# A change to a kernel

A Trainium2 kernel in raw Bass. Each change is traced through the code before it is run; then its result is given, and at the end why.

## The inputs

From the reference program:

~~~python
D_MODEL = 1024
BATCH = 1
SEQ = 512
DEPTH = 1
DEC_BATCH = 8
DEC_SEQ = 4
PAST_LEN = 4096
PAGE_SIZE = 128
N_META = 16
D_CONV = D_MODEL // 2
CONV_W = 31
N_HEADS = 8
HEAD_DIM = 64
D_ATTN = N_HEADS * HEAD_DIM
IDX_HEADS = 8
IDX_DIM = 64
TOP_K_MAX = 256
N_BUCKETS = 32
MAX_EXACT = N_BUCKETS // 2
REL_MAX_DIST = 128
D_FF = 2816
FFN_CONV_W = 3
Q_BLOCK = 64
EPS = 1e-6
ATTN_SCALE = HEAD_DIM ** -0.5
IDX_SCALE = (IDX_HEADS * IDX_DIM) ** -0.5
N_IN = 2 * D_CONV + 3 * D_ATTN + IDX_HEADS * IDX_DIM + IDX_DIM + IDX_HEADS + 2 * D_MODEL
kernel_name = 'hybrid_conformer_dsa_convffn_step'
_drawn_inputs = setup_inputs
def setup_inputs(seed: int = 0) -> dict:
    key = jax.random.key(seed)
    ks = jax.random.split(key, 32)
    n_pages = PAST_LEN // PAGE_SIZE
    n_used = DEC_BATCH * n_pages
    n_pool = n_used + n_used // 4
    def nrm(k, shape, s):
        return jax.random.normal(k, shape, jnp.float32) * s
    return {
        'x_prompt': nrm(ks[0], (BATCH, SEQ, D_MODEL), 1.0),
        'x_sample': nrm(ks[1], (DEC_BATCH, DEC_SEQ, D_MODEL), 1.0),
        'cache_k': nrm(ks[2], (DEPTH, n_pool, PAGE_SIZE, N_HEADS, HEAD_DIM), 1.0),
        'cache_v': nrm(ks[3], (DEPTH, n_pool, PAGE_SIZE, N_HEADS, HEAD_DIM), 1.0),
        'cache_idx_k': nrm(ks[4], (DEPTH, n_pool, PAGE_SIZE, IDX_DIM), 1.0),
        'page_table': jax.random.permutation(ks[5], n_pool)[:n_used].reshape(DEC_BATCH, n_pages).astype(jnp.int32),
        'state_conv': nrm(ks[6], (DEPTH, DEC_BATCH, CONV_W - 1, D_CONV), 0.5),
        'state_ffn_conv': nrm(ks[7], (DEPTH, DEC_BATCH, FFN_CONV_W - 1, D_FF), 1.0),
        'meta_tokens': nrm(ks[8], (N_META, D_MODEL), 1.0),
        'g_attn_norm': 1.0 + nrm(ks[9], (DEPTH, D_MODEL), 0.02),
        'w_in': nrm(ks[10], (DEPTH, D_MODEL, N_IN), D_MODEL ** -0.5),
        'conv_w': nrm(ks[11], (DEPTH, CONV_W, D_CONV), CONV_W ** -0.5),
        'conv_b': nrm(ks[12], (DEPTH, D_CONV), 0.02),
        'conv_ln_g': 1.0 + nrm(ks[13], (DEPTH, D_CONV), 0.02),
        'conv_ln_b': nrm(ks[14], (DEPTH, D_CONV), 0.02),
        'w_a_out': nrm(ks[15], (DEPTH, D_CONV, D_MODEL), D_CONV ** -0.5),
        'q_norm_g': 1.0 + nrm(ks[16], (DEPTH, HEAD_DIM), 0.02),
        'k_norm_g': 1.0 + nrm(ks[17], (DEPTH, HEAD_DIM), 0.02),
        'rel_bias': nrm(ks[18], (N_BUCKETS, N_HEADS), 0.5),
        'w_b_out': nrm(ks[19], (DEPTH, D_ATTN, D_MODEL), D_ATTN ** -0.5),
        'w_o': nrm(ks[20], (DEPTH, D_MODEL, D_MODEL), D_MODEL ** -0.5),
        'g_ffn_norm': 1.0 + nrm(ks[21], (DEPTH, D_MODEL), 0.02),
        'w_up': nrm(ks[22], (DEPTH, D_MODEL, 2 * D_FF), D_MODEL ** -0.5),
        'ffn_conv_w': nrm(ks[23], (DEPTH, FFN_CONV_W, D_FF), FFN_CONV_W ** -0.5),
        'ffn_conv_b': nrm(ks[24], (DEPTH, D_FF), 0.02),
        'w_down': nrm(ks[25], (DEPTH, D_FF, D_MODEL), D_FF ** -0.5),
    }
def setup_inputs(seed=0):
    import zlib
    import numpy as np
    out = dict(_drawn_inputs(seed))
    spreads = {}
    factors = {'conv_b': 4.132,
     'conv_ln_g': 6.946,
     'conv_ln_b': 8.0,
     'q_norm_g': 8.0,
     'k_norm_g': 8.15,
     'g_ffn_norm': 2.707,
     'ffn_conv_b': 5.733,
     'rel_bias': 3.137}
    for name, (base, spread) in spreads.items():
        noise = np.random.default_rng([zlib.crc32(name.encode()), seed]).standard_normal(out[name].shape)
        drawn = base * np.exp(spread * noise) if base else spread * noise
        out[name] = __import__('jax').numpy.asarray(drawn.astype(out[name].dtype))
    for name, factor in factors.items():
        out[name] = (out[name] * factor).astype(out[name].dtype)
    return out
~~~

## The kernel

This version passes the check below. Parts that the changes do not touch are left out, as marked.

~~~python
from contextlib import ExitStack
import numpy as np
import concourse.bass as bass
from concourse import mybir
F32 = mybir.dt.float32
F32R = mybir.dt.float32r
F16 = mybir.dt.float16
I32 = mybir.dt.int32
U32 = mybir.dt.uint32
ALU = mybir.AluOpType
ACT = mybir.ActivationFunctionType
AX = mybir.AxisListType
D_MODEL, SEQ, DEC_BATCH, DEC_SEQ = 1024, 512, 8, 4
PAST_LEN, PAGE_SIZE, N_META = 4096, 128, 16
D_CONV, CONV_W, N_HEADS, HEAD_DIM = 512, 31, 8, 64
IDX_DIM, TOP_K, N_BUCKETS, REL_MAX_DIST = 64, 256, 32, 128
D_FF, FFN_CONV_W, EPS = 2816, 3, 1e-6
ATTN_SCALE = HEAD_DIM ** -0.5
IDX_SCALE = (N_HEADS * IDX_DIM) ** -0.5
NS = DEC_BATCH * DEC_SEQ
NPR = SEQ + N_META
T = NS + NPR
HALF = T // 2
P = 128
NT = -(-T // P)
ROWS = [min(P, T - P * r) for r in range(NT)]
KM = D_MODEL // P
KC = D_CONV // P
# ... lines 29 to 36 left out
REACH = 480
TOEP = REACH + P
# ... lines 39 to 48 left out
def _pack_layout():
    at = 0
# ... lines 51 to 62 left out
def shape_constants():
# ... lines 64 to 99 left out
    toep = np.zeros((N_BUCKETS + 1, TOEP + P - 1), np.float32)
# ... lines 101 to 111 left out
    def __call__(self, instruction, sem=None, free=False):
# ... lines 113 to 126 left out
def build_in(nc, IN, OUT, ctx):
# ... lines 128 to 132 left out
    def region(nbytes):
        at = top[0]
# ... lines 135 to 149 left out
    LONG = region(17920 + 10240 + 11232 + 33600)
# ... lines 151 to 153 left out
    SEL = region(4 * T * 4)
# ... lines 155 to 173 left out
    ident, ones = C("ident"), C("ones")
# ... lines 175 to 181 left out
    qT, kT = q("qT", [P, KC, T]), q("kT", [P, KC, T])
# ... lines 183 to 193 left out
    toep_hot, toep_row = q("toep_hot", [N_BUCKETS + 1, TOEP + P - 1]), q("toep_row", [N_HEADS, TOEP + P - 1])
# ... lines 195 to 198 left out
    qis = q("qis", [P, DEC_BATCH, 2, NS])
    wB = q("wB", [P, DEC_BATCH, N_HEADS * DEC_SEQ])
    q = Place(ATT, 33600)
    gluT = q("gluT", [P, KC, GLU_T])
    hT = q("hT", [P, KC, T])
    sig = q("sig", [P, T])
    stn = q("stn", [120, 2, 512])
# ... lines 206 to 212 stand in the diff
    m1 = q("m1", [P, KM, T])
    sgb = Place(SGB, KM * T * 4)("sgb", [P, KM, T])
    x2T = Place(SGB, KM * T * 4)("x2T", [P, KM, T])
    q = Place(M1, 2 * KM * T * 4)
    q = Place(SGB, KM * T * 4)
    scoreT = q("scoreT", [P, NS, JT])
    ta, tb, tc = q("ta", [P, NS * JT]), q("tb", [P, NS * JT]), q("tc", [P, NS * JT])
    sel = Place(SEL, 4 * T * 4)("sel", [P, 4, T])
    compared = Place(IDX, 11232)("compared", [P, NT - 1, T])
    TAPS_A = 16
    diag_w = [nc.alloc_sbuf_tensor_at(f"diag_w{i}", [P, TAPS_A - i, P], F32, offset=SA + 8448 + TAPS_A * P * 4 * i) for i in range(2)]
    tapped = [nc.alloc_sbuf_tensor_at(f"tapped{i}", [P, T], F32, offset=at) for i, at in enumerate((SA + 8448 + CONV_W * P * 4, IDX + (NT - 1) * T * 4))]
# ... lines 225 to 233 left out
    qdup = nc.alloc_sbuf_tensor_at("qdup", [NS, N_HEADS, 2, IDX_DIM], F32, offset=q.at)
# ... lines 235 to 257 left out
    for i in range(3):
        at = LONG + 16384 * i
# ... lines 260 to 296 left out
    mxs, sums, rinv, posS, eqtot = st(248, 2), st(250, 2), st(252, 2), st(254), st(255)
# ... lines 298 to 302 left out
    UB = nc.alloc_psum_tensor("UB", [P, 2, 512], F32)
# ... lines 304 to 322 left out
    def fview(buf, i):
        k, n, _ = fblocks[i]
# ... lines 325 to 330 left out
    products += [("ga", n) for n in range(4, KM)] + [("cv", c) for c in range(2)] + [(k, n) for k in ("gb", "ya") for n in range(KM)]
    products += [("at", a) for a in range(NT * N_HEADS)]
# ... lines 333 to 342 left out
    for key in products:
        if key[0] not in ("at", "cv", "ua", "ub", "dn"):
# ... lines 345 to 348 left out
    for i in range(len(blocks)):
        loads_at.append((loads_at[i - 2] if i >= 2 else 0) + 16 * len(blocks[i][3]))
    g_ready, g_freed = sem("g_ready"), [sem("g_freed0"), sem("g_freed1")]
    s_pack, s_rows, s_misc = sem("s_pack"), sem("s_rows"), sem("s_misc")
    s_x = [sem(f"s_x{r}") for r in range(NT)]
    s_out = sem("s_out")
    s_y = [sem("s_y0"), sem("s_y1")]
    names = """cols_ready cols_done toep_ready toep_done toep_scr toep_loaded x_sq x_scaled x_trans xn_done qk_nat
# ... lines 357 to 369 stand in the diff
    s_qb = [sem(f"s_qb{i}") for i in range(4)]
    s_ksel = [sem(f"s_ksel{i}") for i in range(4)]
    s_vsel = [sem(f"s_vsel{i}") for i in range(4)]
    scr_q = scratch("scr_q", [NS, 512])
    scr_row = scratch("scr_row", [DEC_BATCH, 4 * TOP_K], I32)
    scr_tok = scratch("scr_tok", [DEC_BATCH, 4 * TOP_K])
    scr_toep = scratch("scr_toep", [N_HEADS, TOEP + P - 1])
# ... lines 377 to 389 left out
    def att_tile(r):
        t0, n = tiles(r)
        first = max(t0, NS)
        return first, t0 + n - first, t0 + n - NS, REACH - (first - NS)
# ... lines 394 to 401 left out
    def ready(eng, key):
        eng.wait_ge(g_ready, turn[key] + 1)
    def freed(eng, key):
        eng.wait_ge(g_freed[turn[key] % 2], turn[key] // 2 + 1)
    def bank(key):
        return G[turn[key] % 2], (g_freed[turn[key] % 2], turn[key] // 2 + 1)
# ... lines 408 to 413 left out
    COMPARE = 32
# ... lines 415 to 446 left out
    def conv_done(eng):
        eng.wait_ge(S["pool_tap"], CONV_W - 1)
        eng.wait_ge(S["dve_tap"], CONV_W)
# ... lines 450 to 453 left out
    def _(sp):
# ... lines 455 to 459 left out
        for dst, src in ((rows_norm[0:1, :], IN["g_attn_norm"]), (rows_norm[1:2, :], IN["g_ffn_norm"]),
                         (rows_conv[0:CONV_W, :], IN["conv_w"][0]), (rows_conv[31:32, :], IN["conv_b"]),
                         (rows_conv[32:33, :], IN["conv_ln_g"]), (rows_conv[33:34, :], IN["conv_ln_b"]),
                         (rows_ffn[0:FFN_CONV_W, :], IN["ffn_conv_w"][0]), (rows_ffn[3:4, :], IN["ffn_conv_b"]),
                         (toep_hot[:, :], IN["c_toep"]), (relb[0:N_BUCKETS, :], IN["rel_bias"])):
# ... lines 465 to 474 left out
        for i, (name, k, n, parts) in enumerate(blocks):
# ... lines 476 to 478 left out
            if name == "yb":
                conv_done(sp)
                sp.wait_ge(S["prompt_mask"], NT - 1)
# ... lines 482 to 490 left out
            if name == "wo0":
                sp.wait_ge(S["new_used"], 2)
            if name == "wo1":
                sp.wait_ge(S["at_o"], NT * N_HEADS)
                for r in range(NT):
                    for p0, m, src in x_rows(r):
                        sp.dma_start(xres[p0:p0 + m, r, :], src).then_inc(S["xres_loaded"], 16)
                ready(sp, ("yb", 0))
                sp.dma_start(fstn[:, :], IN["state_ffn_conv"][0].rearrange("b e c -> (b e) c")).then_inc(S["fst_loaded"], 16)
# ... lines 500 to 504 left out
        for i, (k, n, parts) in enumerate(fblocks):
# ... lines 506 to 509 left out
            elif i >= NF + 3:
                sp.wait_ge(S["dn_half"], (i - 3 - NF) // 2 + 1)
# ... lines 512 to 514 left out
    def _(pe):
        def begin(key):
# ... lines 517 to 519 left out
            if key[0] not in ("at", "cv", "ua", "ub", "dn"):
                at = block_at[block_of(key)]
                pe.wait_ge(w_loaded[at % 2], loads_at[at])
# ... lines 523 to 525 left out
        def natural(key, n):
            r = key[1]
            t0, rows = tiles(r)
# ... lines 529 to 557 left out
        pe.wait_ge(S["relpad_done"], 1)
# ... lines 559 to 562 left out
        pe.wait_ge(S["toep_done"], 1)
# ... lines 564 to 574 left out
        for r in range(NT):
# ... lines 576 to 579 left out
            if r == 1:
                pe.wait_ge(S["q_dup"], 1)
# ... lines 582 to 590 left out
        for r in range(NT):
# ... lines 592 to 594 left out
            pe.transpose(TB[:, 1, 0:rows], kinat[0:rows, r, 0:2 * IDX_DIM], ident[0:rows, 0:rows]).then_inc(S["t1_ready"], 1)
# ... lines 596 to 629 left out
        for h in range(N_HEADS):
            lo = 64 * (h % 2)
# ... lines 632 to 638 left out
        pe.wait_ge(S["newsc_done"], 1)
        pe.matmul(TB[:, 0, 0:NS], C("place", NS), newsc[:, :], start=True, stop=True).then_inc(S["newcol_ready"], 1)
        pe.wait_ge(S["seg_done"], 1)
        pe.wait_ge(S["newcol_done"], 1)
        for i in range(4 * N_HEADS):
            r, h = 1 + i // N_HEADS, i % N_HEADS
            t0, rows, seen, _ = att_tile(r)
            if i >= 2:
                pe.wait_ge(S["pi_relu"], i - 1)
            buf, lo = (TB, UB)[i % 2], 64 * (h % 2)
# ... lines 649 to 700 left out
        for i in range(2 * KC):
            if i >= 1:
                pe.wait_ge(S["st_done"], i)
            pe.transpose(TB[:, 0, 0:120], stn[:, i // KC, (i % KC) * P:(i % KC + 1) * P], ident[0:120, 0:120]).then_inc(S["st_ready"], 1)
        taps_done = [0]
        def conv_taps(count):
            for _ in range(count):
# ... lines 708 to 711 left out
                half, at = divmod(k, TAPS_A)
                if k == 0:
                    begin(("cv", c))
                if at == 0:
                    pe.wait_ge(S["diag_w_ready"], 2 * c + half + 1)
# ... lines 717 to 722 left out
                if k == TAPS_A - 1:
                    last.then_inc(S["diag_used"], 1)
                if k == CONV_W - 1:
                    last.then_inc(g_ready, 1)
        pe.wait_ge(S["st_done"], 2 * KC)
        freed(pe, ("a", KC - 1))
        conv_taps(8)
        pe.wait_ge(S["pair_ready"], 1)
        pe.matmul(TB[0:NS, 1, 32:34], C("pick"), thr_need[:, 0:2], start=True, stop=True).then_inc(S["pick_ready"], 1)
# ... lines 732 to 739 left out
        pe.wait_ge(S["st_done"], 2 * KC)
        freed(pe, ("a", KC - 1))
        for i, (a, b, _) in enumerate(CONV_ROWS):
            if i >= 1:
                pe.wait_ge(S["cvo_done"], i)
            for c in range(KC):
                last = pe.transpose(TB[0:b - a, 0, c * P:(c + 1) * P], gluT[:, c, a:b], ident)
            last.then_inc(S["cvo_ready"], 1)
        for n in range(4):
            transposed(("gb", n), KM, 512, (n % 4) * P, xnT)
        for stage in range(2):
            if stage == 0:
                conv_done(pe)
            else:
                pe.wait_ge(S["ln_sq"], KC)
            for i, (a, b) in enumerate(halves()):
                for c in range(KC):
                    src = hT[:, c, a:b] if stage == 0 else gluT[:, c, a:b]
                    last = pe.matmul(UB[:, i, 0:b - a], ones, src, start=(c == 0), stop=(c == KC - 1))
            last.then_inc(S["ln_mm"], 1)
            for n in range(4 + 2 * stage, 6 + 2 * stage):
                transposed(("gb", n), KM, 512, (n % 4) * P, xnT)
        pe.wait_ge(S["silu_done"], KC)
        for n in range(KM):
            transposed(("ya", n), KC, D_MODEL, n * P, hT)
        def logits(a):
# ... lines 766 to 775 stand in the diff
            t0, rows, _, _ = att_tile(r)
            pe.wait_ge(S["at_prob"], a + 1)
            if a >= 1:
                pe.wait_ge(S["at_pT"], a)
            step = P if rows > 64 else rows
            for k in range(r + 1):
                last = pe.transpose(UB[0:ROWS[k], 0, k * step:k * step + rows], pr[a % 2][0:rows, k * P:k * P + ROWS[k]],
                                    ident[0:rows, 0:rows])
            last.then_inc(S["at_trans"], 1)
            pe.wait_ge(S["at_pT"], a + 1)
            if a >= 1:
                pe.wait_ge(S["at_o"], a)
            lo = 64 * (h % 2)
            for k in range(r + 1):
                last = pe.matmul(TB[lo:lo + 64, 0, 0:rows], vnat[0:ROWS[k], k, h * 64:(h + 1) * 64], pT[0:ROWS[k], k, 0:rows],
                                 start=(k == 0), stop=(k == r))
            last.then_inc(S["at_pv"], 1)
        pe.wait_ge(S["cvo_done"], len(CONV_ROWS))
        for h in range(N_HEADS):
            lo = 64 * (h % 2)
# ... lines 796 to 801 stand in the diff
            if bb == 0 and g:
                pe.wait_ge(S["pv_masked"], g)
            for qq in range(DEC_SEQ):
                i = DEC_SEQ * bb + qq
                last = pe.matmul(UB[:, 1, 0:TOP_K], relpad[:, 120 - 8 * i:248 - 8 * i], hotk[:, qq * TOP_K:(qq + 1) * TOP_K],
                                 start=(i == 0), stop=(i == 15))
            last.then_inc(S["hotk_used"], 1)
            if bb == GROUP - 1:
                for i in range(16):
                    tt = 16 * g + i
                    pe.matmul(UB[:, 1, TOP_K:TOP_K + NS], relpad[:, 120 - 8 * i:248 - 8 * i], newhot[:, tt * NS:(tt + 1) * NS],
                              start=(i == 0), stop=(i == 15))
        def group_logits(g):
            rows = slice(g * P, (g + 1) * P)
            pe.wait_ge(S["qk_done"], 16 * (g + 1))
            if g:
                pe.wait_ge(S["ov_done"], g)
            for c in range(2):
                pe.transpose(TB[:, 1, c * P:(c + 1) * P], lgat[:, g, c, :], ident)
            pe.transpose(TB[:, 1, 256:288], lnew[:, rows], ident[0:NS, 0:NS])
            pe.matmul(TB[:, 1, 300:301], C("spread", NS)[:, rows], nold[0:NS], start=True, stop=True)
            pe.matmul(TB[:, 1, 304:336], C("spread", NS)[:, rows], newneg[:, :], start=True, stop=True).then_inc(S["grp_lt"], 1)
        def group_probs(g):
            pe.wait_ge(S["grp_prob"], g + 1)
            for c in range(2):
                pe.transpose(TB[:, 1, c * P:(c + 1) * P], lts[:, c * P:(c + 1) * P], ident)
            pe.transpose(TB[0:NS, 1, 256:384], lts[:, 256:288], ident).then_inc(S["grp_pt"], 1)
        def values_sum(i):
            g, il = i // 16, i % 16
            if il == 0:
                pe.wait_ge(S["grp_ptd"], g + 1)
                pe.matmul(UB[:, 1, :], psnew[:, :], vnat[0:NS, 0, :], start=True, stop=False, skip_group_check=True).then_inc(S["new_used"], 1)
            buf, arrived, count = value_buffer(i)
            pe.wait_ge(arrived, count)
            at = 32 * (il // 4)
            for c in range(2):
                last = pe.matmul(UB[at:at + 32, 1, :], psT[:, c, il, :], buf[:, c, :], start=False, stop=(il == 15 and c == 1), skip_group_check=True)
            last.then_inc(S["pv_used"], 1)
        def group_out(g):
            pe.wait_ge(S["pv_masked"], g + 1)
            for c in range(KC):
                last = pe.matmul(TB[:, 1, c * 16:(c + 1) * 16], ovm[:, c * P:(c + 1) * P], C("token_of"), start=True, stop=True)
            last.then_inc(S["ov_ready"], 1)
        pe.wait_ge(S["newhot_loaded"], 16)
        pe.wait_ge(S["relpad_done"], 2)
# ... lines 847 to 862 left out
        pe.wait_ge(S["at_o"], NT * N_HEADS)
        pe.wait_ge(S["at_pT"], NT * N_HEADS)
# ... lines 865 to 867 left out
        pe.wait_ge(S["ov_done"], 2)
        for n in range(KM):
            transposed(("yb", n), KC, D_MODEL, n * P, oT)
        pe.wait_ge(S["yb_done"], KM)
        pe.wait_ge(S["xres_loaded"], 16 * X_PIECES)
        def square_sum(n):
            pe.wait_ge(S["x2_sq"], n + 1)
            for i, (a, b) in enumerate(halves()):
                last = pe.matmul(UB[:, i, 0:b - a], ones, sq560[:, a:b], start=(n == 0), stop=(n == KM - 1))
            last.then_inc(S["x2_mm"], 1)
        for n in range(KM):
            out, w = begin(("wo", n)), weights(("wo", n), KM, 512)
            for i, (a, b) in enumerate(halves()):
                for k in range(KM):
                    last = pe.matmul(out[:, i, 0:b - a], w[:, k, (n % 4) * P:(n % 4 + 1) * P], m1[:, k, a:b], start=(k == 0), stop=(k == KM - 1))
                    for r in range(NT if k == 0 else 0):
                        t0, rows = tiles(r)
# ... lines 885 to 892 left out
        pe.wait_ge(S["fst_loaded"], 16)
        for f in range(NF):
            last = pe.transpose(TB[:, f // 11, (f % 11) * 16:(f % 11 + 1) * 16], fstn[:, f * P:(f + 1) * P], ident[0:16, 0:16])
        last.then_inc(S["fst_ready"], 1)
# ... lines 897 to 900 left out
        for f in range(NF):
            pe.wait_ge(S["f_split"], f + 1)
            for kind, c in (("ua", 0), ("ub", P)):
                out = begin((kind, f))
                for i, (a, b) in enumerate(halves()):
                    for k in range(KM):
                        if f == 0 and kind == "ua" and i == 0:
                            pe.wait_ge(S["xn2_done"], k + 1)
# ... lines 909 to 911 left out
        def state_rows():
            pe.wait_ge(S["ua_in"], 2 * NF)
            for i in range(6):
                if i >= 1:
                    pe.wait_ge(S["tail_done"], i)
                for f in range(4 * i, min(4 * i + 4, NF)):
                    last = pe.transpose(TB[0:18, 0, (f % 4) * P:(f % 4 + 1) * P], atail[:, f, :], ident)
                last.then_inc(S["tail_trans"], 1)
        def out_trans(n):
            freed(pe, ("dn", n))
            if n >= 1:
                pe.wait_ge(S["y_nat"], n)
            for r in range(NT):
                t0, rows = tiles(r)
                last = pe.transpose(UB[0:rows, r // 4, (r % 4) * P:(r % 4 + 1) * P], x2T[:, n, t0:t0 + rows], ident)
            last.then_inc(S["y_trans"], 1)
        for n in range(KM):
            out = begin(("dn", n))
            for j in range(2):
                block = NF + 2 * n + j
                pe.wait_ge(S["f_split"], block + 1)
                for i, (a, b) in enumerate(halves()):
                    for k in range(HALF_F):
                        f = HALF_F * j + k
                        if n == 0 and i == 0:
                            pe.wait_ge(S["hf_split"], f + 1)
                        last = three_passes(out[:, i, 0:b - a], fview(whi, block)[:, k, :], fview(wlo, block)[:, k, :], hfH[f][:, a:b], hfL[f][:, a:b],
                                            f == 0, f == NF - 1)
                last.then_inc(g_ready if j else S["dn_half"], 1)
# ... lines 941 to 946 left out
    def _(dve):
        step = InOrder(dve, S["dv_own"])
# ... lines 949 to 961 left out
        step(dve.tensor_copy(relpad[:, 120:128], relb[0:N_BUCKETS, :]), S["relpad_done"])
# ... lines 963 to 969 left out
        def xn_out(r):
            t0, rows = tiles(r)
# ... lines 972 to 1007 left out
        dve.wait_ge(S["newcol_ready"], 1)
        step(dve.tensor_scalar(segS[:, 1024:], TB[:, 0, 0:NS], C("unplaced"), None, ALU.add), S["newcol_done"])
        dve.wait_ge(S["seg_done"], 1)
        for i in range(4 * N_HEADS):
            r, h = 1 + i // N_HEADS, i % N_HEADS
            _, rows, seen, u0 = att_tile(r)
# ... lines 1014 to 1018 left out
        def search_step():
# ... lines 1020 to 1031 left out
            for r in range(1, NT):
                _, rows, seen, _ = att_tile(r)
                at = r - 1 if i == COMPARE else r + 3
# ... lines 1035 to 1053 left out
        for s, key in enumerate(SLOTS):
            kind, r = key
            if kind in "qk":
                t0, rows = tiles(r)
# ... lines 1058 to 1061 left out
                step(dve.tensor_reduce(ssq[0:rows, 0:8], natsq[0:rows, :].rearrange("p (h d) -> p h d", d=64), AX.X, ALU.add), S["kin_done"])
# ... lines 1063 to 1087 left out
        for r in range(1, NT):
            _, rows, seen, _ = att_tile(r)
# ... lines 1090 to 1095 left out
            step(dve.tensor_scalar(sc, rank, 1.0, BIG, ALU.subtract, ALU.mult), S["prompt_mask"])
        step(dve.tensor_copy(thr_need[:, 0:1], bitsS[:, 0:1].bitcast(F32)))
        step(dve.tensor_copy(thr_need[:, 1:2], needS), S["pair_ready"])
        dve.wait_ge(S["pick_ready"], 1)
# ... lines 1100 to 1139 left out
        for x in range(2 * DEC_BATCH):
# ... lines 1141 to 1147 left out
            for qq in range(2):
                keys = slice(qq * JT, (qq + 1) * JT)
                step(dve.tensor_tensor(other[:, keys, 32:48], other[:, keys, 0:16], offj.unsqueeze(2).to_broadcast([P, JT, 16]), ALU.mult),
                     S["hot_raw"] if qq else None, free=True)
# ... lines 1152 to 1154 left out
        dve.wait_ge(S["st_done"], 2 * KC)
        w = conv_col[:, DVE_CHUNK, :]
        out, dec = conv_out(hT[:, DVE_CHUNK, :])
        for k in range(CONV_W):
            a, b = conv_views(DVE_CHUNK, k)
            if k == 0:
                dve.tensor_scalar(dec, b, w[:, 0:1], w[:, 31:32], ALU.mult, ALU.add)
                dve.tensor_scalar(out, a, w[:, 0:1], w[:, 31:32], ALU.mult, ALU.add).then_inc(S["dve_tap"], 1)
            else:
                dve.wait_ge(S["dve_tap"], k)
                dve.scalar_tensor_tensor(dec, b, w[:, k:k + 1], dec, ALU.mult, ALU.add)
                dve.scalar_tensor_tensor(out, a, w[:, k:k + 1], out, ALU.mult, ALU.add).then_inc(S["dve_tap"], 1)
        conv_done(dve)
        def halved(x):
            return x.rearrange("p (i t) -> p i t", i=2)
        dve.wait_ge(S["ln_mm"], 1)
        for c in range(KC):
            step(dve.scalar_tensor_tensor(halved(hT[:, c, :]), UB[:, :, 0:HALF], -1.0 / D_CONV, halved(hT[:, c, :]), ALU.mult, ALU.add), S["ln_ready"])
        dve.wait_ge(S["ln_mm"], 2)
        step(dve.tensor_scalar(halved(lnt[:, 0, :]), UB[:, :, 0:HALF], 1.0 / D_CONV, EPS, ALU.mult, ALU.add))
        rsqrt(lnt[:, 1, :], lnt[:, 0, :], lnt[:, 2, :])
        for c in range(KC):
            step(dve.tensor_tensor(hT[:, c, :], hT[:, c, :], lnt[:, 1, :], ALU.mult), S["ln_ready"])
# ... lines 1178 to 1197 stand in the diff
            g, qq = i // 16, i % 4
            dve.wait_ge(s_ksel[i % 4], 32 * (i // 4 + 1))
            dve.wait_ge(s_qb[i % 4], 16 * (i // 4 + 1))
            x = ksel[i % 4]
            step(dve.tensor_tensor(x[:, :, :], x[:, :, :], qB[:, qq, :].unsqueeze(1).to_broadcast([P, 2, 512]), ALU.mult))
            col = (i % 16) * 8
            for c in range(2):
                last = dve.tensor_reduce(lgat[:, g, c, col:col + 8], x[:, c, :].rearrange("p (h d) -> p h d", d=64), AX.X, ALU.add)
# ... lines 1206 to 1208 left out
        for n in range(KM):
            src, free = bank(("ya", n))
            ready(dve, ("ya", n))
            freed(dve, ("ga", n))
# ... lines 1213 to 1215 left out
        def hot_buckets(b):
            dve.wait_ge(S["tok_loaded"], 16 * (b + 1))
            if b >= 1:
                dve.wait_ge(S["hotk_used"], b)
# ... lines 1220 to 1223 left out
            step(dve.scalar_tensor_tensor(hotk[:, :], tokB[:, :], C("bucket_lo", N_BUCKETS), hotk[:, :], ALU.is_ge, ALU.mult), S["hotk_ready"])
        def group_max(g):
            dve.wait_ge(S["grp_scaled"], g + 1)
# ... lines 1227 to 1229 left out
            step(dve.tensor_tensor(lts[:, :], UB[:, 1, 0:288], lts[:, :], ALU.add))
            step(dve.tensor_tensor(lts[:, :], lts[:, :], negs[:, :], ALU.add))
            step(dve.tensor_reduce(gmx, lts[:, :], AX.X, ALU.max, negate=True), S["grp_max"])
        def group_prob(g):
            dve.wait_ge(S["grp_exp"], g + 1)
            step(dve.reciprocal(gsum, gsum))
            step(dve.tensor_scalar(lts[:, :], lts[:, :], gsum, None, ALU.mult), S["grp_prob"])
        def group_out(g):
            dve.wait_ge(S["pv_used"], 16 * (g + 1))
            own = C("head_of").unsqueeze(2).to_broadcast([P, N_HEADS, HEAD_DIM])
            step(dve.tensor_tensor(ovm[:, :].rearrange("p (h d) -> p h d", d=HEAD_DIM), UB[:, 1, :].rearrange("p (h d) -> p h d", d=HEAD_DIM), own, ALU.mult), S["pv_masked"])
            dve.wait_ge(S["ov_ready"], g + 1)
# ... lines 1242 to 1248 stand in the diff
            if a + 1 < NT * N_HEADS:
                at_max(a + 1)
            if a + EARLY_KEYS < NS:
                key_product(a + EARLY_KEYS)
            if a in AT_HOT:
                hot_buckets(AT_HOT[a])
            if a in AT_LOGITS:
# ... lines 1256 to 1261 left out
        def low_weights(i):
            dve.wait_ge(S["f_high"], i + 1)
            step(dve.tensor_tensor(fview(wlo, i), fview(wraw, i), fview(whi, i).bitcast(F32), ALU.subtract), S["f_split"])
        for n in range(KM):
            src, free = bank(("yb", n))
            ready(dve, ("yb", n))
            freed(dve, ("gb", n))
            step(dve.tensor_tensor(halved(sgb[:, n, :]), src[:, :, 0:HALF], halved(sgb[:, n, :]), ALU.mult), free)
            step(dve.tensor_tensor(m1[:, n, :], m1[:, n, :], sgb[:, n, :], ALU.add), S["yb_done"])
        for i in range(3):
            low_weights(i)
        dve.wait_ge(S["x2_mm"], KM)
        step(dve.tensor_scalar(halved(rstd560[:, :]), UB[:, :, 0:HALF], 1.0 / D_MODEL, EPS, ALU.mult, ALU.add))
        rsqrt(rt560[:, :], rstd560[:, :], sq560[:, :])
        for n in range(KM + 1):
            if n < KM:
                if n >= 2:
                    dve.wait_ge(S["xn2_done"], n - 1)
                step(dve.scalar_tensor_tensor(acv[n % 2][:, :], x2T[:, n, :], norm_col[:, n, 1:2], rt560[:, :], ALU.mult, ALU.mult), S["xn2_val"], free=True)
            if n >= 1:
                dve.wait_ge(S["xn2_high"], n)
                step(dve.tensor_tensor(xnL[:, n - 1, :], acv[(n - 1) % 2][:, :], xnH[:, n - 1, :].bitcast(F32), ALU.subtract), S["xn2_done"], free=True)
        dve.wait_ge(S["fst_done"], 1)
        for i in range(2):
            step(dve.memset(aext[i][:, 0:FEXT], 0.0))
        def ffn_conv(f):
# ... lines 1288 to 1290 left out
            dve.wait_ge(S["ua_in"], 2 * f + 2)
# ... lines 1292 to 1299 left out
        def ffn_gate(f):
            src, free = bank(("ub", f))
            ready(dve, ("ub", f))
            dve.wait_ge(S["ua_silu"], f + 1)
            step(dve.tensor_tensor(halved(hf[f][:, :]), src[:, :, 0:HALF], halved(acv[f % 2][:, :]), ALU.mult), free)
        def low_hidden(f):
            dve.wait_ge(S["hf_high"], f + 1)
            step(dve.tensor_tensor(hfL[f][:, :], hf[f][:, :], hfH[f][:, :].bitcast(F32), ALU.subtract), S["hf_split"], free=True)
# ... lines 1308 to 1318 left out
        for n in range(KM):
            src, free = bank(("dn", n))
            ready(dve, ("dn", n))
            step(dve.tensor_tensor(halved(x2T[:, n, :]), src[:, :, 0:HALF], halved(x2T[:, n, :]), ALU.add), free)
            for i in (NF + 4 + 2 * n, NF + 5 + 2 * n):
                if i < len(fblocks):
                    low_weights(i)
    @block.scalar
    def _(act):
        step = InOrder(act, S["act_own"])
        for r in range(NT):
            rows = ROWS[r]
            act.wait_ge(s_x[r], 16 * len(x_rows(r)))
# ... lines 1332 to 1339 stand in the diff
            src = TB[:, 0, :].rearrange("p (c t) -> p c t", t=P)[:, :, 0:rows]
            step(act.activation(dst[:, :, t0:t0 + rows], src, ACT.Copy), S["nat_done"], free=True)
        for r in range(NT):
            rows = ROWS[r]
            src, free = bank(("qi", r))
            ready(act, ("qi", r))
            if r >= 2:
                act.wait_ge(S["nat_trans"], r - 1)
            step(act.activation(nat[r % 2][0:rows, :], src[0:rows, 0, :], ACT.Copy), free, free=True)
            if r == 0:
                freed(act, ("qi", 0))
                twice = nat[0][0:NS, :].rearrange("p (h d) -> p h d", d=IDX_DIM).unsqueeze(2).to_broadcast([NS, N_HEADS, 2, IDX_DIM])
                step(act.activation(qdup[:, :, :, :], twice, ACT.Copy), S["q_dup"], free=True)
            if r >= 1:
                take_nat(r - 1, qiT, r - 1)
            if r == 1:
                act.wait_ge(S["t1_ready"], 1)
                act.wait_ge(S["qis_clear"], 1)
                for a in range(2):
                    half = slice(64 * a, 64 * a + 64)
                    last = act.activation(qis[half, :, a, :].rearrange("p b (h q) -> p h b q", h=N_HEADS),
                                          TB[half, 1, 0:8 * NS].rearrange("p (h b q) -> p h b q", h=N_HEADS, b=DEC_BATCH), ACT.Copy)
                step(last, S["t1_done"], free=True)
        for r in range(NT):
            rows = ROWS[r]
            src, free = bank(("kw", r))
# ... lines 1366 to 1370 left out
        for r in range(NT):
            t0, rows = tiles(r)
# ... lines 1373 to 1398 left out
        for i in range(4 * N_HEADS):
            r = 1 + i // N_HEADS
            _, rows, seen, _ = att_tile(r)
# ... lines 1402 to 1404 left out
            flat = (TB, UB)[i % 2][0:rows, :, :].rearrange("p a b -> p (a b)")[:, 0:seen]
            step(act.activation(srel[i % 2][0:rows, 0:seen], flat, ACT.Relu), S["pi_relu"], free=True)
        for s, key in enumerate(SLOTS):
# ... lines 1408 to 1410 left out
            if kind in "qk":
                ready(act, key)
                if s >= 1:
                    act.wait_ge(S["kin_done"], s)
# ... lines 1415 to 1426 left out
        for i in range(2 * KC):
            half, c = i // KC, i % KC
            act.wait_ge(S["st_ready"], i + 1)
# ... lines 1430 to 1435 left out
        for x in range(2 * DEC_BATCH):
            if x == 10:
                conv_take(0)
            act.wait_ge(S["hot_raw"], x + 1)
            other = hot_b[x % 2]
            act.activation(other[:, :, 16:32], other[:, :, 0:16], ACT.Copy, scale=C("page_of")).then_inc(S["hot_page"], 1)
            act.wait_ge(S["hot_page"], x + 1)
# ... lines 1443 to 1445 left out
        for i, (a, b, batches) in enumerate(CONV_ROWS):
            act.wait_ge(S["cvo_ready"], i + 1)
            if i >= 1:
                act.wait_ge(S["cvo_stored"], 16 * stored)
            step(act.activation(cvo[0:b - a, :], TB[0:b - a, 0, :], ACT.Copy), S["cvo_done"])
            if not batches:
                act.dma_start(OUT["p_conv"][0, 0], cvo[0:EXT, :]).then_inc(S["cvo_stored"], 16)
                stored += 1
            for m, batch in enumerate(batches):
                p0 = m * (EXT + DEC_SEQ) + DEC_SEQ
                act.dma_start(OUT["s_conv"][0, batch], cvo[p0:p0 + EXT, :]).then_inc(S["cvo_stored"], 16)
# ... lines 1457 to 1461 left out
        act.wait_ge(S["cvo_ready"], len(CONV_ROWS))
        for c in range(KC):
            act.wait_ge(S["ln_ready"], c + 1)
            step(act.activation(gluT[:, c, 0:T], hT[:, c, :], ACT.Square), S["ln_sq"], free=True)
        for n in range(4, KM):
            gate("gb", n)
        for c in range(KC):
            act.wait_ge(S["ln_ready"], KC + c + 1)
            step(act.activation(hT[:, c, :], hT[:, c, :], ACT.Silu, bias=conv_col[:, c, 33:34], scale=conv_col[:, c, 32:33]), S["silu_done"], free=True)
        act.wait_ge(S["cvo_stored"], 16 * (1 + DEC_BATCH))
        ready(act, ("ya", KM - 1))
        act.wait_ge(S["toep_scr"], 16)
        act.dma_start(toep[:, :, :], bass.AP(scr_toep.tensor, 0, [[1, P], [TOEP + P - 1, N_HEADS], [1, TOEP]])).then_inc(S["toep_loaded"], 16)
        act.wait_ge(S["new_lg"], 1)
        for a in range(2):
            last = act.activation(lnew[:, :].rearrange("p (t h) -> p h t", h=N_HEADS)[:, a::2],
                                  TB[0:NS, a, 0:4 * NS].rearrange("p (h t) -> p h t", t=NS), ACT.Copy)
        step(last, S["new_done"], free=True)
        def at_exp(a):
            r = a // N_HEADS
            _, rows, seen, _ = att_tile(r)
# ... lines 1483 to 1490 stand in the diff
            act.wait_ge(S["grp_max"], g + 1)
            step(act.activation(lts[:, :], lts[:, :], ACT.Exp, bias=gmx, accum_out=gsum), S["grp_exp"], free=True)
        def group_turn(g):
            act.wait_ge(S["grp_pt"], g + 1)
            act.wait_ge(S["psT_clear"], 1)
            x = TB[:, 1, 0:256].rearrange("p (c i h) -> p c i h", c=2, h=N_HEADS)
            for m in range(4):
                act.activation(psT[:, :, m::4, 8 * m:8 * m + 8], x[:, :, m::4, :], ACT.Copy)
            step(act.activation(psnew[:, :], TB[0:NS, 1, 256:384], ACT.Copy), S["grp_ptd"], free=True)
        at_exp(0)
        for a in range(NT * N_HEADS):
            r, h = a // N_HEADS, a % N_HEADS
            t0, rows, seen, _ = att_tile(r)
            act.wait_ge(S["at_rinv"], a + 1)
            x = pr[a % 2][0:rows, NS:NS + seen]
            step(act.activation(x, x, ACT.Copy, scale=rinv[0:rows, a % 2:a % 2 + 1]), S["at_prob"], free=True)
            if a + 1 < NT * N_HEADS:
                at_exp(a + 1)
            act.wait_ge(S["at_trans"], a + 1)
            if a >= 1:
                act.wait_ge(S["at_pv"], a)
            full, width = min(r + 1, 4), P if rows > 64 else rows
            last = act.activation(pT[:, 0:full, 0:rows], UB[:, 0, 0:4 * width].rearrange("p (c t) -> p c t", t=width)[:, 0:full, 0:rows], ACT.Copy)
            if r == 4:
                last = act.activation(pT[0:ROWS[4], 4, 0:rows], UB[0:ROWS[4], 0, 4 * width:4 * width + rows], ACT.Copy)
            step(last, S["at_pT"], free=True)
            act.wait_ge(S["at_pv"], a + 1)
            lo = 64 * (h % 2)
            step(act.activation(oT[lo:lo + 64, h // 2, t0:t0 + rows], TB[lo:lo + 64, 0, 0:rows], ACT.Copy), S["at_o"], free=True)
# ... lines 1520 to 1523 left out
        def high_weights(i):
            act.wait_ge(f_loaded[i % 3], f_loads[i])
            step(act.activation(fview(whi, i), fview(wraw, i), ACT.Copy), S["f_high"], free=True)
        for n in range(KM):
# ... lines 1528 to 1530 left out
            if n >= 1:
                act.wait_ge(S["x2_mm"], n)
# ... lines 1533 to 1535 left out
        act.wait_ge(S["fst_ready"], 1)
        step(act.activation(fst[:, :, :].rearrange("p (a f) e -> p a f e", a=2),
                            TB[:, :, 0:11 * 16].rearrange("p a (f e) -> p a f e", e=16), ACT.Copy), S["fst_done"])
        def up_in(f):
# ... lines 1540 to 1543 left out
            if f >= 2:
                act.wait_ge(S["ua_conv"], f - 1)
# ... lines 1546 to 1554 left out
        for n in range(KM):
            act.wait_ge(S["xn2_val"], n + 1)
            step(act.activation(xnH[:, n, :], acv[n % 2][:, :], ACT.Copy), S["xn2_high"], free=True)
        for f in range(NF):
# ... lines 1559 to 1561 left out
            act.wait_ge(S["ua_conv"], f + 1)
# ... lines 1563 to 1570 left out
        for i in range(6):
            n = min(4, NF - 4 * i) * P
            act.wait_ge(S["tail_trans"], i + 1)
            step(act.activation(tailn[:, 4 * i * P:4 * i * P + n], TB[0:18, 0, 0:n], ACT.Copy), S["tail_done"], free=True)
        for n in range(KM):
# ... lines 1576 to 1578 left out
            act.wait_ge(S["y_trans"], n + 1)
# ... lines 1580 to 1585 left out
    def _(pool):
        pool.wait_ge(S["toep_done"], 1)
        pool.dma_start(scr_toep, toep_row[:, :]).then_inc(S["toep_scr"], 16)
# ... lines 1589 to 1591 left out
        pool.wait_ge(S["pages_done"], 1)
# ... lines 1593 to 1617 left out
        def diagonals(i):
            c, half = i // 2, i % 2
            if i == 2:
                pool.wait_ge(S["diag_used"], 1)
# ... lines 1622 to 1625 left out
            pool.tensor_tensor(diag_w[half][:, :, :], ident.unsqueeze(1).to_broadcast([P, n, P]), w.unsqueeze(2).to_broadcast([P, n, P]), ALU.mult)\
                .then_inc(S["diag_w_ready"], 1)
        diagonals(0)
        diagonals(1)
        pool.wait_ge(S["prompt_mask"], NT - 1)
        pool.wait_ge(S["st_done"], 2 * KC)
# ... lines 1632 to 1634 left out
        def tap_product(k):
            a, b = conv_views(POOL_CHUNK, k)
            to, to_dec = (out, dec) if k == 0 else conv_out(tapped[k % 2])
            bias = w[:, 31:32] if k == 0 else 0.0
            if k >= 3:
                pool.wait_ge(S["pool_tap"], k - 2)
            pool.tensor_scalar(to_dec, b, w[:, k:k + 1], bias, ALU.mult, ALU.add)
            pool.tensor_scalar(to, a, w[:, k:k + 1], bias, ALU.mult, ALU.add).then_inc(S["pool_product"], 1)
        def tap_sum(k):
            pool.wait_ge(S["pool_product"], k + 1)
            if k >= 2:
                pool.wait_ge(S["pool_tap"], k - 1)
            x, x_dec = conv_out(tapped[k % 2])
            pool.tensor_tensor(dec, dec, x_dec, ALU.add)
            pool.tensor_tensor(out, out, x, ALU.add).then_inc(S["pool_tap"], 1)
# ... lines 1650 to 1666 left out
        def values(i):
            if 20 <= i < 24:
                pool.wait_ge(S["qk_done"], NS)
            elif i >= 4:
                pool.wait_ge(S["pv_used"], i - 3 if i < 20 else i - 7)
            gather(v_rows, value_buffer(i)[0], value_buffer(i)[1], i)
        def tokens(b):
            if b >= 1:
                pool.wait_ge(S["hotk_ready"], b)
            pool.dma_start(tokB[:, :], bass.AP(scr_tok.tensor, 4 * TOP_K * b, [[0, N_BUCKETS], [1, 4 * TOP_K]])).then_inc(S["tok_loaded"], 16)
        pool.wait_ge(S["prompt_mask"], NT - 1)
# ... lines 1678 to 1686 left out
        pool.dma_start(newhot[:, :], IN["c_new"]).then_inc(S["newhot_loaded"], 16)
# ... lines 1688 to 1706 left out
        pool.wait_ge(S["tail_done"], 6)
# ... lines 1708 to 1712 left out
        for n in range(KM):
            pool.wait_ge(S["y_nat"], n + 1)
# ... lines 1715 to 1722 left out
        pool.wait_ge(S["cvo_stored"], 16 * (1 + DEC_BATCH))
# ... lines 1724 to 1749 left out
~~~

## The check

Each version is built for the chip and then run in the instruction-level simulator with its race detector on. The run must end, and the outputs must be finite and agree with the reference within bounds. A version can fail by a data race, a semaphore race, a deadlock, NaN or inf, wrong values, a read of memory that it has not written, or a refusal by the build. The simulator fills memory that was never written with NaN and refuses most reads of bytes that still belong to an earlier tile.

## Change 1, to the kernel above

~~~diff
--- before.py
+++ after.py
@@ -206,7 +206,6 @@
     cvo = q("cvo", [120, 512])
     q = Place(ATT, 33600)
     toep = q("toep", [P, N_HEADS, TOEP])
-    lg = [q(f"lg{i}", [P, T]) for i in range(2)]
     pr = [q(f"pr{i}", [P, T]) for i in range(2)]
     pT = q("pT", [P, NT, P])
     q = Place(M1, KM * T * 4)
@@ -357,13 +356,13 @@
         qk_sq nat_trans nat_done t1_ready t1_done w_diag q_stored ki_trans ki_done sc_ready sc_done newsc_ready
         seg_ready seg_done newcol_done pi_ready pi_relu pi_acc cnt_ready bis_ready diag_ready bcast_ready
         rank_ready rank_mm hot_ready cmp_ready cmp_free list_ready list_stored list_loaded qk_done stn_loaded
-        st_ready st_done cvo_ready cvo_done cvo_stored ln_sq ln_mm ln_ready silu_done at_max at_exp at_prob
-        at_trans at_pT at_pv at_o new_lg new_done hotk_ready hotk_used tok_loaded grp_lt grp_scaled grp_max
-        grp_exp grp_prob grp_pt grp_ptd pv_used new_used pv_masked ov_ready ov_done at_rinv psT_clear yb_done
-        x2_sq x2_mm xn2_done fst_ready fst_done fst_loaded ua_in ua_conv ua_silu xres_loaded y_trans y_nat
-        tail_trans tail_done dv_own act_own kin_done q_dup newsc_done newcol_ready pair_ready pick_ready
-        pages_done relpad_done prompt_mask newhot_loaded f_high f_split xn2_val xn2_high hf_high hf_split
-        dn_half hot_raw hot_page dve_tap pool_tap pool_product diag_w_ready diag_used qis_clear""".split()
+        st_ready st_done cvo_ready cvo_done cvo_stored ln_sq ln_mm ln_ready silu_done at_max at_prob at_trans
+        at_pT at_pv at_o new_lg new_done hotk_ready hotk_used tok_loaded grp_lt grp_scaled grp_max grp_exp
+        grp_prob grp_pt grp_ptd pv_used new_used pv_masked ov_ready ov_done at_rinv psT_clear yb_done x2_sq
+        x2_mm xn2_done fst_ready fst_done fst_loaded ua_in ua_conv ua_silu xres_loaded y_trans y_nat tail_trans
+        tail_done dv_own act_own kin_done q_dup newsc_done newcol_ready pair_ready pick_ready pages_done
+        relpad_done prompt_mask newhot_loaded f_high f_split xn2_val xn2_high hf_high hf_split dn_half hot_raw
+        hot_page dve_tap pool_tap pool_product diag_w_ready diag_used qis_clear""".split()
     S = {n: sem(n) for n in names}
     k_stored = [sem("k_stored0"), sem("k_stored1")]
     s_kraw = sem("s_kraw")
@@ -766,10 +765,14 @@
             r, h = a // N_HEADS, a % N_HEADS
             t0, rows, seen, _ = att_tile(r)
             out, lo = begin(("at", a)), 64 * (h % 2)
+            u0 = att_tile(r)[3]
             for c in range(0, seen, 512):
                 d = min(c + 512, seen)
-                last = pe.matmul(out[0:rows, c // 512, 0:d - c], qT[lo:lo + 64, h // 2, t0:t0 + rows],
-                                 kT[lo:lo + 64, h // 2, NS + c:NS + d], start=True, stop=True)
+                x = out[0:rows, c // 512, 0:d - c]
+                pe.matmul(x, qT[lo:lo + 64, h // 2, t0:t0 + rows], kT[lo:lo + 64, h // 2, NS + c:NS + d], start=True, stop=False)
+                if r:
+                    pe.matmul(x, ident[0:rows, 0:rows], sel[0:rows, r - 1, NS + c:NS + d], start=False, stop=False)
+                last = pe.matmul(x, ident[0:rows, 0:rows], toep[0:rows, h, TOEP - u0 - d:TOEP - u0 - c][:, ::-1], start=False, stop=True)
             last.then_inc(g_ready, 1)
         def weighted_sum(a):
             r, h = a // N_HEADS, a % N_HEADS
@@ -796,6 +799,7 @@
             last = pe.matmul(TB[0:NS, h % 2, h // 2 * NS:(h // 2 + 1) * NS], kT[lo:lo + 64, h // 2, 0:NS], qT[lo:lo + 64, h // 2, 0:NS], start=True, stop=True)
         last.then_inc(S["new_lg"], 1)
         pe.wait_ge(S["new_done"], 1)
+        pe.wait_ge(S["toep_loaded"], 16)
         def bias(b):
             g, bb = b // GROUP, b % GROUP
             pe.wait_ge(S["hotk_ready"], b + 1)
@@ -1178,20 +1182,18 @@
         for i in range(2):
             step(dve.memset(pr[i][:, 0:NS], 0.0))
         def at_max(a):
-            r, h = a // N_HEADS, a % N_HEADS
-            _, rows, seen, u0 = att_tile(r)
-            src, free = bank(("at", a))
+            r = a // N_HEADS
+            _, rows, seen, _ = att_tile(r)
+            src, _ = bank(("at", a))
             ready(dve, ("at", a))
-            x = lg[a % 2][0:rows, 0:seen]
             flat = src[0:rows, :, :].rearrange("p a b -> p (a b)")[:, 0:seen]
-            step(dve.scalar_tensor_tensor(x, flat, ATTN_SCALE, toep[0:rows, h, TOEP - u0 - seen:TOEP - u0][:, ::-1], ALU.mult, ALU.add), free)
-            if r:
-                step(dve.tensor_tensor(x, x, sel[0:rows, r - 1, NS:NS + seen], ALU.add))
-            step(dve.tensor_reduce(mxs[0:rows, a % 2:a % 2 + 1], x, AX.X, ALU.max, negate=True), S["at_max"])
+            largest = mxs[0:rows, a % 2:a % 2 + 1]
+            step(dve.tensor_reduce(largest, flat, AX.X, ALU.max, negate=True))
+            step(dve.tensor_scalar(largest, largest, ATTN_SCALE, None, ALU.mult), S["at_max"])
         def at_prob(a):
             r = a // N_HEADS
             _, rows, seen, _ = att_tile(r)
-            dve.wait_ge(S["at_exp"], a + 1)
+            freed(dve, ("at", a))
             one = rinv[0:rows, a % 2:a % 2 + 1]
             step(dve.reciprocal(one, sums[0:rows, a % 2:a % 2 + 1]), S["at_rinv"])
         def key_product(i):
@@ -1242,7 +1244,6 @@
             step(dve.tensor_copy(oT[:, :, 16 * g:16 * g + 16], TB[:, 1, 0:64].rearrange("p (c i) -> p c i", i=16)), S["ov_done"])
         ready(dve, ("gb", KM - 1))
         step(dve.memset(psT[:, :, :, :], 0.0), S["psT_clear"])
-        dve.wait_ge(S["toep_loaded"], 16)
         at_max(0)
         for a in range(NT * N_HEADS):
             at_prob(a)
@@ -1332,8 +1333,8 @@
             step(act.activation(xjunk[0:rows, :], xnat[0:rows, r, :], ACT.Square, accum_out=ssq[0:rows, r:r + 1]), S["x_sq"])
             if r == 0:
                 act.wait_ge(S["toep_ready"], 1)
-                act.activation(toep_row[:, 0:512], UB[0:N_HEADS, 0, :], ACT.Copy)
-                step(act.activation(toep_row[:, 512:], UB[0:N_HEADS, 1, 0:TOEP + P - 1 - 512], ACT.Copy), S["toep_done"])
+                act.activation(toep_row[:, 0:512], UB[0:N_HEADS, 0, :], ACT.Copy, scale=1 / ATTN_SCALE)
+                step(act.activation(toep_row[:, 512:], UB[0:N_HEADS, 1, 0:TOEP + P - 1 - 512], ACT.Copy, scale=1 / ATTN_SCALE), S["toep_done"])
         def take_nat(i, dst, r):
             t0, rows = tiles(r)
             act.wait_ge(S["nat_trans"], i + 1)
@@ -1483,8 +1484,10 @@
             act.wait_ge(S["at_max"], a + 1)
             if a >= 2:
                 act.wait_ge(S["at_trans"], a - 1)
-            step(act.activation(pr[a % 2][0:rows, NS:NS + seen], lg[a % 2][0:rows, 0:seen], ACT.Exp, bias=mxs[0:rows, a % 2:a % 2 + 1],
-                                accum_out=sums[0:rows, a % 2:a % 2 + 1]), S["at_exp"], free=True)
+            src, free = bank(("at", a))
+            flat = src[0:rows, :, :].rearrange("p a b -> p (a b)")[:, 0:seen]
+            step(act.activation(pr[a % 2][0:rows, NS:NS + seen], flat, ACT.Exp, bias=mxs[0:rows, a % 2:a % 2 + 1], scale=ATTN_SCALE,
+                                accum_out=sums[0:rows, a % 2:a % 2 + 1]), free, free=True)
         def group_scale(g):
             act.wait_ge(S["grp_lt"], g + 1)
             step(act.activation(lts[:, :], TB[:, 1, 0:288], ACT.Copy, scale=ATTN_SCALE), S["grp_scaled"], free=True)
~~~

### Trace

1. The diff, hunk by hunk.
 - Layout: `lg` (two [P, T] F32 buffers) leaves the ATT area, so `pr` and `pT` move down; `toep` stays.
 - Names: `at_exp` leaves the semaphore list.
 - PE `logits`: adds identity matmuls of `sel` and reversed `toep` into the G bank of ("at", a).
 - PE: adds a wait on `toep_loaded` 16 after `new_done`.
 - DVE `at_max`: reduces PSUM directly, then scales `mxs`; it no longer frees the bank. `at_prob` waits with `freed`.
 - DVE: drops its `toep_loaded` wait.
 - ACT: scales `toep_row` by 1 / ATTN_SCALE.
 - ACT `at_exp`: reads the bank, applies the scale and frees it.

2. Bytes of the new layout. T = 32 + 528 = 560, so a [P, T] F32 buffer takes 2240 bytes a partition. TOEP = 480 + 128 = 608, so `toep` takes 8 * 608 * 4 = 19456. Before, lg held 19456..23936, pr0 began at 23936, pr1 at 26176 and pT at 28416. After, pr0 begins at 19456, pr1 at 21696 and pT at 23936. The space shrinks.

3. The earlier tenants of the same bytes. The same `Place(ATT, 33600)` start also carries, in sequence, `gluT` [P, KC, GLU_T], `hT` [P, KC, T], `sig`, `stn` and, on line 206, `cvo`. With KC = 4 these take 16*GLU_T, 8960, 2240, 4096 and 2048 bytes. The definition of GLU_T is left out, so it is bounded instead. The total must fit 33600, so 16*GLU_T is at most 16256 and GLU_T at most 1016. From below, gluT holds eight decode windows of EXT + DEC_SEQ = 34 columns (`p0 = m * (EXT + DEC_SEQ) + DEC_SEQ`) and 528 prompt columns, which makes 800; 30 columns of left padding would make 830.

4. Where hT lies. At GLU_T = 830 it spans 13280..22240, with chunk 2 at 17760..20000 and chunk 3 at 20000..22240. pr0's first NS = 32 columns are bytes 19456..19584, inside chunk 2. pr1's are 21696..21824, inside chunk 3. For pr0 the overlap needs 16*GLU_T below 19584 and 16*GLU_T + 8960 above 19456, that is GLU_T from 657 to 1223. The bounds 800..1016 lie wholly inside, so the missing definition does not matter. In the old layout pr0 began at 23936, past the end of hT (22240 at 830), in `sig`, and pr1 fell in `stn`.

5. Is hT dead when pr is first written? The first write is on DVE, `step(dve.memset(pr[i][:, 0:NS], 0.0))`, at line 1179. It directly follows line 1177, `step(dve.tensor_tensor(hT[:, c, :], hT[:, c, :], lnt[:, 1, :], ALU.mult), S["ln_ready"])`. No wait stands between; `step` takes only DVE's own semaphore `dv_own`.

6. Readers of hT after that point. ACT runs `act.wait_ge(S["ln_ready"], KC + c + 1)` and then `act.activation(hT[:, c, :], hT[:, c, :], ACT.Silu, ...)`. For c = 2 it waits for 7, for c = 3 for 8. The increment to 8 comes from DVE's last multiply, just before the memset. So ACT's Silu of chunk 2 may start at 7, while DVE goes on to chunk 3 and then zeroes part of chunk 2. ACT also processes chunks 0 and 1 first.

7. Does anything hold DVE until Silu ends? `silu_done` is waited on by PE: `pe.wait_ge(S["silu_done"], KC)`, then `transposed(("ya", n), KC, D_MODEL, n * P, hT)`. DVE's next waits that involve ya are `ready(dve, ("ya", n))`, after the memset. ACT and DVE are separate engines; the Trainium skill's architecture page says they synchronize only through semaphores. The memset is therefore unordered with ACT's read and write of hT, and also with PE's read for ya. If the memset lands after Silu, the first 32 token columns that ya reads are wrong. This is a finding.

8. The later pr accesses. `at_exp(0)` on ACT follows `ready(act, ("ya", KM - 1))`, so its columns NS onward write after PE is through with hT. Only the early memset is misplaced.

9. Reversal indices. Old element j read toep column TOEP - u0 - 1 - j. New piece c reads TOEP - u0 - c - 1 - j', with j = c + j'. For r = 0: rows 96, seen 96, u0 480, slice 32..128. For r = 4: rows 48, seen 528, u0 0, slices 96..608 and 80..96. All are in bounds, and every piece has at most 512 columns, one bank.

10. Accumulation. Each piece opens with start=True, adds sel when r > 0 and ends with toep, consecutively in its own bank. The Trainium skill's PSUM page wants the first matmul of a group to clear the bits, and this order does so. Mask values would be weighed by 1/8; the size of BIG is left out, so no fault is drawn from it.

11. Order of the new PE reads. toep is loaded by a DMA whose `toep_loaded` reaches 16, and PE waits for that. ACT issues the DMA after `toep_scr` and after ya is ready; PE makes ya before this wait, so no cycle shows. sel is written under `prompt_mask` before `pair_ready` in DVE's stepped order, and PE waits for `pair_ready`. That closes it.

12. Bank hand-over. `at_max` incremented `free` before; now only `at_exp` does, once for each key, so the counts in `g_freed` hold. ACT reads after `at_max`, which DVE's scaling step increments after its reduce has read the bank. DVE's `freed(dve, ("at", a))` stands for the removed `at_exp` wait and orders the read of `sums`. This closes.

13. Weighing. The one fault is the pr memset over hT chunks 2 and 3, unordered with ACT's Silu and PE's ya reads. The lack of order holds on every schedule, and the race detector is on. Wrong values would only follow from it. The forecast is a data race at the memset of pr.

Verdict before the run: it fails with a data race (chance of passing: 4 in 100).

### Result

The version failed with a data race.

~~~text
RaceCondition: Single-core race (core 0)
READ(hT_93) without proper synchronization with prior op WRITE(pr0_98) which is DVE instruction #892, but this READ is only synchronized with DVE instructions through #890.
Prior Instruction I-9383 : DVE Memset wait:S[ln_ready]>=8 out=[dt.float32@pr0_98_set:[[560, 128], [1, 32]]] mode=Const constant=0  update:S[dv_own]++1
Current Instruction I-11231 : ACT Activation wait:S[ln_ready]>=7 out=[dt.float32@hT_93_set+1120:[[2240, 128], [1, 560]]] in=[dt.float32@hT_93_set+1120:[[2240, 128], [1, 560]], dt.float32@cols_50_set+101:[[240, 128], [1, 1]], dt.float32@cols_50_set+100:[[240, 128], [1, 1]], 0] func=ActivationFunctionType.Silu  update:S[silu_done]++1
~~~

## Trying a fix

Steps 5 to 7 found this fault. WRITE(pr0_98) is DVE's memset of `pr[0][:, 0:NS]`; READ(hT_93) is ACT's Silu at hT offset 1120, chunk 2, waiting for `ln_ready` 7. The cure must put the memset after PE's `ya` reads too; `pr1` needs the same.

~~~diff
--- before.py
+++ after.py
@@ -1180,6 +1180,4 @@
         for c in range(KC):
             step(dve.tensor_tensor(hT[:, c, :], hT[:, c, :], lnt[:, 1, :], ALU.mult), S["ln_ready"])
-        for i in range(2):
-            step(dve.memset(pr[i][:, 0:NS], 0.0))
         def at_max(a):
             r = a // N_HEADS
@@ -1245,4 +1243,6 @@
         ready(dve, ("gb", KM - 1))
         step(dve.memset(psT[:, :, :, :], 0.0), S["psT_clear"])
+        for i in range(2):
+            step(dve.memset(pr[i][:, 0:NS], 0.0))
         at_max(0)
         for a in range(NT * N_HEADS):
~~~

Before `at_max(0)`, DVE has passed `ready(dve, ("ya", n))` for every n, and PE began those products only after `silu_done` reached KC. Both memsets therefore follow every Silu and every `ya` read of hT. The `at_max` increment still puts them before PE's transposes of `pr`. No wait or semaphore count is added, so no deadlock is expected. The remaining risk is a second fault behind the first, in the new PE sums or in left-out lines. Chance of passing: 87 in 100.

The patched version failed with a data race.

~~~text
PsumBankConflict: PSUM bank conflict (core 0): PE WRITE(G0) and the earlier PE WRITE(G0) both use PSUM bank 0, partitions 0-31, and nothing orders them: the earlier instruction is PE instruction #2744 and engine PE is only synchronized with PE instructions through #2735. PSUM collision: two Tensor Engine matmuls from different row tiles (stationary operands at SBUF partitions 64 and 0, tiling mode 64x64) write the same PSUM bank quadrant (partitions 0-47 and 0-47) without ordering. The PE array runs different row tiles of one tiling mode concurrently; on trn2 this is NRT error 1004 (PSUM_COLLISION) at 4 or more fp32 columns per matmul and silently wrong sums at 1-2 columns. Order the two with a semaphore wait, or put them on different banks. (neuron-cc's scheduler fences such pairs, in a pass concourse does not run; Tile serializes the accesses to each PSUM bank.)
[cut]
~~~

### A second try, on top of the first

The run no longer shows the race of `pr0` with hT: that fault is gone, and another that it hid now shows. The message, cut at its end, names two PE writes of G0, stationary operands at SBUF partitions 64 and 0, mode 64x64, partitions 0-47. Only tile r = 4 has 48 rows. For odd h, `lo` is 64, so the product of `qT` and `kT` runs in the row tile at 64; the added `ident[0:rows, 0:rows]` products contract 48 partitions from 0 and write the same bank. Queue order does not separate row tiles of one mode. The change's identity products set this off. With 96 or 128 rows they contract more than 64 partitions; even h starts at 0. A repair can order the first identity product after the `qT` product. Widening to 128 partitions would read rows of `sel` that are likely unwritten, unless a left-out line writes them.

~~~diff
--- before.py
+++ after.py
@@ -363,5 +363,5 @@
         tail_done dv_own act_own kin_done q_dup newsc_done newcol_ready pair_ready pick_ready pages_done
         relpad_done prompt_mask newhot_loaded f_high f_split xn2_val xn2_high hf_high hf_split dn_half hot_raw
-        hot_page dve_tap pool_tap pool_product diag_w_ready diag_used qis_clear""".split()
+        hot_page dve_tap pool_tap pool_product diag_w_ready diag_used qis_clear at_row""".split()
     S = {n: sem(n) for n in names}
     k_stored = [sem("k_stored0"), sem("k_stored1")]
@@ -770,5 +770,8 @@
                 d = min(c + 512, seen)
                 x = out[0:rows, c // 512, 0:d - c]
-                pe.matmul(x, qT[lo:lo + 64, h // 2, t0:t0 + rows], kT[lo:lo + 64, h // 2, NS + c:NS + d], start=True, stop=False)
+                product = pe.matmul(x, qT[lo:lo + 64, h // 2, t0:t0 + rows], kT[lo:lo + 64, h // 2, NS + c:NS + d], start=True, stop=False)
+                if lo and rows <= 64:
+                    product.then_inc(S["at_row"], 1)
+                    pe.wait_ge(S["at_row"], 2 * (h // 2) + c // 512 + 1)
                 if r:
                     pe.matmul(x, ident[0:rows, 0:rows], sel[0:rows, r - 1, NS + c:NS + d], start=False, stop=False)
~~~

For r = 4, `seen` is 528, so each odd head has two pieces. The awaited counts run 1, 2 for h = 1 up to 7, 8 for h = 7, and each increment stands just before its wait, so PE cannot block itself. `sel` and `toep` then share row tile 0, and a bank's next user waits for `freed`. The new semaphore takes the place of the dropped `at_exp`. The values remain untested, BIG among them. Chance of passing: 85 in 100.

The patched version passed the check.

The run confirms both cures: the moved memset follows the last reader of `hT`, and the wait on `at_row` separates the two row tiles. The values, `BIG` included, passed the bounds; the patched version was not run on a chip. Given up is an overlap: for odd heads of r = 4, PE waits for its own product. That `sel` rows are "likely unwritten" was a guess at left-out lines, on which the patch does not rest. That a bank's next user waits for `freed`, on which the second patch does rest, was also taken from left-out lines, those of `begin`.

## Why change 1 failed

The deciding rule for `hT` is the one that step 7 names: engines run in parallel and synchronize only through semaphores. Before the change the offsets protected these lines: by the estimated sizes the padding columns fell in `sig` and `stn`. A chip can be harmed too: if the memset lands before Silu or before PE's ya reads, `hT` is corrupted. How often is not run.

The rule for the second fault is on the skill's PSUM page: different row tiles may not write one bank at the same time, and software has to order them. Before the change each piece of `logits` was a single product, so no second row tile wrote beside it. Opening the group with `start=True` settles what is accumulated, not when two row tiles write.

The trace in hindsight. The forecast of a data race at the memset was right; steps 4 to 6 decided it.

Step 5 says "`step` takes only DVE's own semaphore `dv_own`"; the message shows the memset waiting for `S[ln_ready]>=8`. DVE raises that semaphore itself, so the missing order stands.

Step 7 says "the first 32 token columns that ya reads are wrong". By the trace's own 830, chunk 2 starts at 17760, so pr0 at 19456 is 1696 bytes in: columns 424 to 455.

Step 13's "The one fault is the pr memset" is false: the run after the first try showed a second. Steps 9 and 10 checked the bank size and the accumulation flags of the new sums, but not the row tiles of their products.

Steps 3 and 4 placed the chunks with an estimated GLU_T; the message confirms chunk 2. Step 11 took the write of `sel` from partly left-out lines.

The patched version keeps the indices of step 9, the accumulation order of step 10 and the bank hand-over of step 12, and it passed.

To carry over. When removing a buffer shifts the later ones in an area reused over time, recompute which earlier tenant each write, such as a memset of padding columns, now covers. Then find the wait that puts that write after the tenant's last read or write on every engine. When products are added to a PSUM sum, compare their contraction sizes and start partitions, for every tile shape: two row tiles of one mode that write the same quadrant of one bank need a wait or an explicit drain between them.
